# Per-parity DMA semaphores for the value and gate loads of the GLA stage

A Trainium2 kernel in raw Bass, reviewed for correctness before it was run.

## The reference

~~~python
import math
import jax
import jax.numpy as jnp
from jax import lax
import numpy as np
D_MODEL = 1024
BATCH = 1
SEQ = 128
DEPTH = 2
DEC_BATCH = 1
DEC_SEQ = 1024
PAST_LEN = 128
GRID_W = 64
N_EVEN = (DEPTH + 1) // 2
N_ODD = DEPTH // 2
ATT_WIDTH = D_MODEL // 2
POOL_WIDTH = D_MODEL - ATT_WIDTH
ATT_HEADS = 4
ATT_DH = ATT_WIDTH // (2 * ATT_HEADS)
ATT_DV = 2 * ATT_DH
Q_BLOCK = 128
ROPE_BASE = 10000.0
POOL_WINDOWS = (2, 4, 8, 16)
POOL_GROUP = POOL_WIDTH // len(POOL_WINDOWS)
GLA_HEADS = 4
GLA_DK_TOTAL = D_MODEL // 2
GLA_DV_TOTAL = D_MODEL
GLA_DK = GLA_DK_TOTAL // GLA_HEADS
GLA_DV = GLA_DV_TOTAL // GLA_HEADS
GATE_RANK = 16
GATE_TEMP = 16.0
CHUNK = 64
ODD_IN = 2 * GLA_DK_TOTAL + 2 * GLA_DV_TOTAL + 2 * GATE_RANK
FFN_HIDDEN = ((8 * D_MODEL + 3 * 256 - 1) // (3 * 256)) * 256
EPS = 1e-6
kernel_name = "hybrid_diffattn_pool_gla_prefix_dit_step"
F32 = jnp.float32
def rmsnorm(x, g):
    xf = x.astype(F32)
    y = xf * lax.rsqrt(jnp.mean(xf * xf, axis=-1, keepdims=True) + EPS)
    return (y * g.astype(F32)).astype(x.dtype)
def adaln(cvec, w, b):
    mod = jax.nn.silu(cvec) @ w + b
    return jnp.split(mod, 6, axis=-1)
def modulate(h, shift, scale):
    return h * (1 + scale) + shift
def axial_rope(x, rows, cols):
    half = ATT_DH // 2
    inv = 1.0 / (ROPE_BASE ** (jnp.arange(0, half, 2, dtype=F32) / half))
    def rot(xh, pos):
        ang = pos[:, None] * inv[None, :]
        ang = jnp.concatenate([ang, ang], axis=-1)
        cos = jnp.cos(ang)[None, :, None, None, :].astype(x.dtype)
        sin = jnp.sin(ang)[None, :, None, None, :].astype(x.dtype)
        x1, x2 = jnp.split(xh, 2, axis=-1)
        return xh * cos + jnp.concatenate([-x2, x1], axis=-1) * sin
    return jnp.concatenate([rot(x[..., :half], rows), rot(x[..., half:], cols)], axis=-1)
def diff_lambda(lam_p, layer):
    lp = lam_p.astype(F32)
    lam_init = 0.8 - 0.6 * math.exp(-0.3 * layer)
    lam = jnp.exp(jnp.sum(lp[0] * lp[1])) - jnp.exp(jnp.sum(lp[2] * lp[3])) + lam_init
    return lam, lam_init
def diff_attention(q, k, v, lam):
    B, Tq = q.shape[0], q.shape[1]
    nb = Tq // Q_BLOCK
    qb = q.reshape(B, nb, Q_BLOCK, ATT_HEADS, 2, ATT_DH).transpose(1, 0, 2, 3, 4, 5)
    scale = ATT_DH ** -0.5
    def one_block(qblk):
        s = jnp.einsum('bqhad,bkhad->bhaqk', qblk, k).astype(F32) * scale
        p = jax.nn.softmax(s, axis=-1)
        a = p[:, :, 0] - lam * p[:, :, 1]
        return jnp.einsum('bhqk,bkhv->bqhv', a.astype(v.dtype), v)
    o = lax.map(one_block, qb)
    return o.transpose(1, 0, 2, 3, 4).reshape(B, Tq, ATT_HEADS, ATT_DV)
def multiscale_pool(u, w_pool, pool_scale):
    B, T, C = u.shape
    cs = jnp.concatenate([jnp.zeros((B, 1, C), F32), jnp.cumsum(u.astype(F32), axis=1)], axis=1)
    t = jnp.arange(T)
    outs = []
    for g, w in enumerate(POOL_WINDOWS):
        lo = jnp.clip(t - w // 2, 0, T)
        hi = jnp.clip(t - w // 2 + w, 0, T)
        csg = cs[..., g * POOL_GROUP:(g + 1) * POOL_GROUP]
        cnt = (hi - lo).astype(F32)[None, :, None]
        ug = u[..., g * POOL_GROUP:(g + 1) * POOL_GROUP].astype(F32)
        y = (csg[:, hi] - csg[:, lo]) / cnt - ug
        outs.append(jnp.einsum('btc,cd->btd', y.astype(u.dtype), w_pool[g]))
    return jnp.concatenate(outs, axis=-1) * pool_scale
def even_project(h, w_in):
    B, T, _ = h.shape
    q, k, v, u = jnp.split(h @ w_in, [ATT_WIDTH, 2 * ATT_WIDTH, 3 * ATT_WIDTH], axis=-1)
    q = q.reshape(B, T, ATT_HEADS, 2, ATT_DH)
    k = k.reshape(B, T, ATT_HEADS, 2, ATT_DH)
    v = v.reshape(B, T, ATT_HEADS, ATT_DV)
    return q, k, v, u
def even_output(o, u, lam_init, subln_g, w_pool, pool_scale, w_out):
    B, T = o.shape[0], o.shape[1]
    o = rmsnorm(o, subln_g.reshape(ATT_HEADS, ATT_DV)) * (1.0 - lam_init)
    p = multiscale_pool(u, w_pool, pool_scale)
    return jnp.concatenate([o.reshape(B, T, ATT_WIDTH).astype(p.dtype), p], axis=-1) @ w_out
def gla_chunked(q, k, v, g, s0):
    B, T = q.shape[0], q.shape[1]
    N = T // CHUNK
    def r(a):
        return a.reshape(B, N, CHUNK, GLA_HEADS, a.shape[-1])
    q, k, v, g = r(q), r(k), r(v), r(g)
    b = jnp.cumsum(g, axis=2)
    b_last = b[:, :, -1]
    q_t = q * jnp.exp(b)
    k_t = k * jnp.exp(-b)
    k_end = k * jnp.exp(b_last[:, :, None] - b)
    mask = jnp.tril(jnp.ones((CHUNK, CHUNK), dtype=bool))
    A = jnp.where(mask, jnp.einsum('bnihd,bnjhd->bnhij', q_t, k_t), 0.0)
    o_intra = jnp.einsum('bnhij,bnjhv->bnihv', A, v)
    kv_chunk = jnp.einsum('bnjhd,bnjhv->bnhdv', k_end, v)
    def step(S, xs):
        qc, decay, kv = xs
        o = jnp.einsum('bihd,bhdv->bihv', qc, S)
        return S * decay[..., None] + kv, o
    S, o_inter = lax.scan(step, s0, (q_t.transpose(1, 0, 2, 3, 4),
                                     jnp.exp(b_last).transpose(1, 0, 2, 3),
                                     kv_chunk.transpose(1, 0, 2, 3, 4)))
    o = o_intra + o_inter.transpose(1, 0, 2, 3, 4)
    return o.reshape(B, T, GLA_HEADS, GLA_DV), S
def gla_project(h, w_in, w_gate_up, b_gate):
    B, T, _ = h.shape
    q, k, v, r, gd = jnp.split(h @ w_in, [GLA_DK_TOTAL, 2 * GLA_DK_TOTAL,
                                         2 * GLA_DK_TOTAL + GLA_DV_TOTAL,
                                         2 * GLA_DK_TOTAL + 2 * GLA_DV_TOTAL], axis=-1)
    q = q.reshape(B, T, GLA_HEADS, GLA_DK).astype(F32) * (GLA_DK ** -0.5)
    k = k.reshape(B, T, GLA_HEADS, GLA_DK).astype(F32)
    v = v.reshape(B, T, GLA_HEADS, GLA_DV).astype(F32)
    gates = []
    for d in range(2):
        logit = gd[..., d * GATE_RANK:(d + 1) * GATE_RANK] @ w_gate_up[d] + b_gate[d]
        gates.append((jax.nn.log_sigmoid(logit.astype(F32)) / GATE_TEMP).reshape(B, T, GLA_HEADS, GLA_DK))
    return q, k, v, r, gates
def gla_bidir(q, k, v, gates, s_f0, s_b0):
    o_f, s_f = gla_chunked(q, k, v, gates[0], s_f0)
    fl = lambda a: jnp.flip(a, axis=1)
    o_b, s_b = gla_chunked(fl(q), fl(k), fl(v), fl(gates[1]), s_b0)
    return o_f + fl(o_b), jnp.stack([s_f, s_b], axis=1)
def gla_output(o, r, norm_g, w_out):
    B, T = o.shape[0], o.shape[1]
    o = rmsnorm(o, norm_g.reshape(GLA_HEADS, GLA_DV)).reshape(B, T, GLA_DV_TOTAL).astype(r.dtype)
    return (o * jax.nn.silu(r)) @ w_out
def swiglu(h, w_in, w_out):
    a, b = jnp.split(h @ w_in, 2, axis=-1)
    return (jax.nn.silu(a) * b) @ w_out
def setup_inputs(seed: int = 0) -> dict:
    key = jax.random.key(seed)
    ks = jax.random.split(key, 32)
    def nrm(k, shape, scale):
        return jax.random.normal(k, shape, F32) * scale
    D = D_MODEL
    return {
        "x_prompt": nrm(ks[0], (BATCH, SEQ, D), 1.0),
        "x_sample": nrm(ks[1], (DEC_BATCH, DEC_SEQ, D), 1.0),
        "c": nrm(ks[2], (DEC_BATCH, D), 1.0),
        "cache_attn_k": nrm(ks[3], (DEC_BATCH, N_EVEN, PAST_LEN, ATT_HEADS, 2, ATT_DH), 1.0),
        "cache_attn_v": nrm(ks[4], (DEC_BATCH, N_EVEN, PAST_LEN, ATT_HEADS, ATT_DV), 1.0),
        "state_gla": nrm(ks[5], (DEC_BATCH, N_ODD, 2, GLA_HEADS, GLA_DK, GLA_DV), 0.5),
        "c_ctx": nrm(ks[6], (D,), 1.0),
        "norm1_g": 1.0 + nrm(ks[7], (DEPTH, D), 0.05),
        "norm2_g": 1.0 + nrm(ks[8], (DEPTH, D), 0.05),
        "w_mod": nrm(ks[9], (DEPTH, D, 6 * D), 0.5 * D ** -0.5),
        "b_mod": nrm(ks[10], (DEPTH, 6 * D), 0.02),
        "w_in_even": nrm(ks[11], (N_EVEN, D, 3 * ATT_WIDTH + POOL_WIDTH), D ** -0.5),
        "lam_params": nrm(ks[12], (N_EVEN, 4, ATT_DH), 0.1),
        "subln_g": 1.0 + nrm(ks[13], (N_EVEN, ATT_WIDTH), 0.05),
        "w_pool": nrm(ks[14], (N_EVEN, len(POOL_WINDOWS), POOL_GROUP, POOL_GROUP), POOL_GROUP ** -0.5),
        "pool_scale": 1.0 + nrm(ks[15], (N_EVEN, POOL_WIDTH), 0.1),
        "w_out_even": nrm(ks[16], (N_EVEN, D, D), D ** -0.5),
        "w_in_odd": nrm(ks[17], (N_ODD, D, ODD_IN), D ** -0.5),
        "w_gate_up": nrm(ks[18], (N_ODD, 2, GATE_RANK, GLA_DK_TOTAL), GATE_RANK ** -0.5),
        "b_gate": nrm(ks[19], (N_ODD, 2, GLA_DK_TOTAL), 0.1),
        "gla_norm_g": 1.0 + nrm(ks[20], (N_ODD, GLA_DV_TOTAL), 0.05),
        "w_out_odd": nrm(ks[21], (N_ODD, GLA_DV_TOTAL, D), GLA_DV_TOTAL ** -0.5),
        "w_ffn_in": nrm(ks[22], (DEPTH, D, 2 * FFN_HIDDEN), D ** -0.5),
        "w_ffn_out": nrm(ks[23], (DEPTH, FFN_HIDDEN, D), FFN_HIDDEN ** -0.5),
        "final_g": 1.0 + nrm(ks[24], (D,), 0.05),
    }
def reference(x_prompt, x_sample, c, cache_attn_k, cache_attn_v, state_gla, c_ctx,
              norm1_g, norm2_g, w_mod, b_mod, w_in_even, lam_params, subln_g, w_pool,
              pool_scale, w_out_even, w_in_odd, w_gate_up, b_gate, gla_norm_g, w_out_odd,
              w_ffn_in, w_ffn_out, final_g):
    xp, xs = x_prompt, x_sample
    Bp = xp.shape[0]
    n_lat = xs.shape[1]
    n_rows = n_lat // GRID_W
    rows = jnp.repeat(jnp.arange(n_rows, dtype=F32), GRID_W)
    cols = jnp.tile(jnp.arange(GRID_W, dtype=F32), n_rows)
    ks_new, vs_new, ss_new = [], [], []
    for l in range(DEPTH):
        m_ctx = adaln(c_ctx, w_mod[l], b_mod[l])
        m_lat = [m[:, None, :] for m in adaln(c, w_mod[l], b_mod[l])]
        hp = modulate(rmsnorm(xp, norm1_g[l]), m_ctx[0], m_ctx[1])
        hs = modulate(rmsnorm(xs, norm1_g[l]), m_lat[0], m_lat[1])
        i = l // 2
        if l % 2 == 0:
            lam, lam_init = diff_lambda(lam_params[i], l)
            q, k, v, u = even_project(hp, w_in_even[i])
            o = diff_attention(q, k, v, lam)
            out_p = even_output(o, u, lam_init, subln_g[i], w_pool[i], pool_scale[i], w_out_even[i])
            ks_new.append(k)
            vs_new.append(v)
            q, k, v, u = even_project(hs, w_in_even[i])
            q = axial_rope(q, rows, cols)
            k = axial_rope(k, rows, cols)
            k_all = jnp.concatenate([k, cache_attn_k[:, i].astype(k.dtype)], axis=1)
            v_all = jnp.concatenate([v, cache_attn_v[:, i].astype(v.dtype)], axis=1)
            o = diff_attention(q, k_all, v_all, lam)
            out_s = even_output(o, u, lam_init, subln_g[i], w_pool[i], pool_scale[i], w_out_even[i])
        else:
            q, k, v, r, gates = gla_project(hp, w_in_odd[i], w_gate_up[i], b_gate[i])
            z0 = jnp.zeros((Bp, GLA_HEADS, GLA_DK, GLA_DV), F32)
            o, s_ctx = gla_bidir(q, k, v, gates, z0, z0)
            out_p = gla_output(o, r, gla_norm_g[i], w_out_odd[i])
            ss_new.append(s_ctx)
            q, k, v, r, gates = gla_project(hs, w_in_odd[i], w_gate_up[i], b_gate[i])
            st = state_gla[:, i].astype(F32)
            o, _ = gla_bidir(q, k, v, gates, st[:, 0], st[:, 1])
            out_s = gla_output(o, r, gla_norm_g[i], w_out_odd[i])
        xp = xp + m_ctx[2] * out_p
        xs = xs + m_lat[2] * out_s
        hp = modulate(rmsnorm(xp, norm2_g[l]), m_ctx[3], m_ctx[4])
        hs = modulate(rmsnorm(xs, norm2_g[l]), m_lat[3], m_lat[4])
        xp = xp + m_ctx[5] * swiglu(hp, w_ffn_in[l], w_ffn_out[l])
        xs = xs + m_lat[5] * swiglu(hs, w_ffn_in[l], w_ffn_out[l])
    y_prompt = rmsnorm(xp, final_g)
    y_sample = rmsnorm(xs, final_g)
    new_attn_k = jnp.stack(ks_new, axis=1)
    new_attn_v = jnp.stack(vs_new, axis=1)
    new_gla_state = jnp.stack(ss_new, axis=1)
    return (y_prompt, y_sample, new_attn_k, new_attn_v, new_gla_state)
_drawn_inputs = setup_inputs
def setup_inputs(seed=0):
    import zlib
    import numpy as np
    out = dict(_drawn_inputs(seed))
    spreads = {}
    factors = {'cache_attn_k': 5.096,
     'cache_attn_v': 4.338,
     'state_gla': 8.0,
     'lam_params': 3.79,
     'subln_g': 3.496,
     'pool_scale': 2.696,
     'gla_norm_g': 5.919,
     'norm2_g': 2.883}
    for name, (base, spread) in spreads.items():
        noise = np.random.default_rng([zlib.crc32(name.encode()), seed]).standard_normal(out[name].shape)
        drawn = base * np.exp(spread * noise) if base else spread * noise
        out[name] = jnp.asarray(drawn.astype(out[name].dtype))
    for name, factor in factors.items():
        out[name] = (out[name] * factor).astype(out[name].dtype)
    return out
~~~

## The kernel before

This version failed with a semaphore race:

~~~text
SemaphoreRace: PE (I-10984) waits for semaphore $143 s7_v_in >= 16, which can be met by SP (I-9847) (incremented it to 16) and also by SP (I-9855) (incremented it to 32): on hardware the wait may pass after either.
~~~

Parts that the change does not touch are left out, as marked.

~~~python
from contextlib import ExitStack
from functools import partial
import concourse.bass as bass
from concourse import mybir
F32 = mybir.dt.float32
F32R = mybir.dt.float32r
U32 = mybir.dt.uint32
ALU = mybir.AluOpType
ACT = mybir.ActivationFunctionType
AX_X = mybir.AxisListType.X
P = 128
D = 1024
KT = D // P
CTX = 128
LAT = 1024
T = CTX + LAT
NC = 3
CW = T // NC
EPS = 1e-6
HEADS = 4
HIDDEN = 2816
FFN_PAIRS = HIDDEN // (2 * P)
LAM_INIT = 0.2
DH = 64
WINDOWS = (2, 4, 8, 16)
GCH = 64
NCHUNK = T // GCH
NT = T // P
GATE_TEMP = 16.0
DK_SCALE = float(P) ** -0.5
SHIFT1, SCALE1, GATE1, SHIFT2, SCALE2, GATE2 = range(6)
PAD = 8
PADW = PAD + CTX + 2 * PAD + LAT + PAD
EVEN_TILES = 16
U0, Q0, K0, V0 = 0, 4, 8, 12
MOD_FIRST = 2 * KT
ODD_TILES = 24
GLA_TILES = 8
# ... lines 39 to 49 left out
def build(nc, inp, out):
# ... lines 51 to 53 left out
    XB = 4 * KT * T
    C0 = 6656
    HH0, HL0, X0, W0 = C0, C0 + XB, C0 + 2 * XB, C0 + 3 * XB
    END = nc.sbuf_usable_end - base
# ... lines 58 to 88 left out
    hl = at("hl", [P, KT, T], F32R, HL0)
    hh_f32 = at("hh_f32", [P, KT, T], F32, HH0)
    hl_f32 = at("hl_f32", [P, KT, T], F32, HL0)
    x = at("x", [P, KT, T], F32, X0)
    O_OFF = [HH0 + 8 * T * h for h in range(HEADS)]
# ... lines 94 to 98 left out
    xs_dram = nc.dram_tensor("x_spill", [P, KT, T], F32, kind="Internal").ap()
    gla_dram = nc.dram_tensor("gla_spill", [GLA_TILES * HEADS, P, T], F32, kind="Internal").ap()
    nstage = [0]
    semaphores = []
    def stage():
# ... lines 104 to 106 left out
        psum = s.enter_context(nc.psum_tensor(f"ps{k}", [P, 8, 512], F32))
        def sem(name):
            semaphores.append(nc.alloc_semaphore(f"s{k}_{name}"))
# ... lines 110 to 125 left out
    class ModulationBeside:
        SEGS = 4
        def __init__(self, sem, k, ps, offset, m0, per_pair, scales=()):
            self.m0, self.per_pair, self.scales = m0, per_pair, scales
            self.wmt = [at(f"wmt{k}_{j}", [P, D], F32, offset + j * 4 * D) for j in range(2)]
            self.silu_row = at(f"silu_row{k}", [P, 2, D], F32, offset + 8 * D)
            self.part = at(f"mpart{k}", [P, 4, 2, self.SEGS], F32, offset + 16 * D)
            self.acc = at(f"macc{k}", [P, 4, 2], F32, offset + 16 * D + 128)
            assert per_pair <= 4 and offset + 16 * D + 160 <= END, (offset + 16 * D + 160, END)
# ... lines 135 to 153 left out
        def multiply(self, dve, i, t):
# ... lines 155 to 161 left out
            for v in range(2):
                wait(dve, self.wmt_used, i, 2 * n, 2 * t + v)
                for g in range(self.SEGS):
                    seg = slice(g * w, (g + 1) * w)
                    last = dve.scalar_tensor_tensor(out=self.unused[:, 0, seg], in0=self.wmt[t % 2][:, seg], scalar=1.0,
                                                    in1=self.silu_row[:, v, seg], op0=ALU.mult, op1=ALU.mult,
                                                    accum_out=self.part[:, t, v, g:g + 1])
                last.then_inc(self.wmt_used, 1)
        def take(self, dve, i):
            n = self.per_pair
            wait(dve, self.wmt_used, i, 2 * n, 2 * n)
            dve.tensor_reduce(self.acc[:, 0:n], self.part[:, 0:n], AX_X, ALU.add).then_inc(self.summed_up, 1)
            wait(dve, self.summed_up, i, 1, 1)
            dve.tensor_tensor(mod_flat[:, bass.ds(i * n + self.m0, n)], self.acc[:, 0:n],
# ... lines 176 to 182 left out
    def modulation():
        s, sem, ps, k = stage()
        SL = 6
        NM = 2 * SL
# ... lines 187 to 257 left out
    HALF = KT // 2
    halves = [slice(0, HALF), slice(HALF, KT)]
    class Norm:
        order = range(KT)
        bytes = 4 * T
        def __init__(self, sem, k, ps, offset, n, layer=None, shift=None, spill=False, final=None):
# ... lines 264 to 266 left out
            self.bank = [ps[:, 6 + c % 2, 0:CW] for c in range(NC)]
            self.sq = [hh_f32[:, :, cs[c]] for c in range(NC)]
            self.xn = [hl_f32[:, :, cs[c]] for c in range(NC)]
            self.squared = [sem(f"squared{c}") for c in range(NC)]
# ... lines 271 to 398 left out
    def projection(w_dram, n_tiles, w_off, result=None, spill=None, residual=None, extra=None, pooling=False,
                   prepare=None, mods=None):
        s, sem, ps, k = stage()
        with s:
            WB = 4 * D
# ... lines 404 to 603 left out
    def ffn(layer, norm):
        s, sem, ps, k = stage()
        with s:
# ... lines 607 to 625 left out
            N = FFN_PAIRS
# ... lines 627 to 748 left out
    def attention(qkvu, w_off):
        s, sem, ps, k = stage()
        KALL = T + CTX
        UN = NT
        UNITS = HEADS * UN
        KB = NT
        with s:
# ... lines 756 to 817 left out
            BLOCKS = (range(0, 4), range(4, 8), range(8, 9))
# ... lines 819 to 1160 left out
    def odd_projection(w_dram):
        s, sem, ps, k = stage()
        TILES = 6
        PAIRS = 3 * HEADS
        NB = 4
        QK, V, R = range(3)
        GROUPS = [range(2 * g, min(2 * g + 2, NT)) for g in range((NT + 1) // 2)]
        with s:
            WB = 4 * D
# ... lines 1170 to 1199 left out
            COPIES = 2 * NC + len(GROUPS)
            PARTS = 4 * NC + len(GROUPS)
            V_DONE = 2 * NC + len(GROUPS)
# ... lines 1203 to 1363 left out
                    mm.then_inc(extra_mm, 1)
                for p in range(PAIRS):
                    if p % 3 == V:
                        by_token(p)
                    else:
                        by_feature(p)
            @block.vector
            def _(dve):
                def beside(p, t):
                    mods.multiply(dve, p, t)
                def gate_sums(h):
                    dve.wait_ge(soft_step, 3 * h + 3)
                    if h == 0:
                        dve.wait_ge(small_in, 32)
                    dve.scalar_tensor_tensor(out=z[:], in0=z[:], scalar=0.0, in1=soft[:], op0=ALU.min,
                                             op1=ALU.subtract).then_inc(gate_sum, 1)
                    dve.wait_ge(gate_sum, h + 1)
                    need(dve, sums_out, 32 * h)
                    dve.tensor_tensor_scan(decay_sum[:, 0], scan_mask[:], z[:, 0], 0.0, ALU.mult, ALU.add).then_inc(scanned, 1)
                    dve.tensor_tensor_scan(decay_sum[:, 1, ::-1], scan_mask[:], z[:, 1, ::-1], 0.0, ALU.mult,
                                           ALU.add).then_inc(scanned, 1)
                ahead.vector(dve)
                ahead.all_ready(dve)
                for c in range(NC):
                    dve.wait_ge(extra_mm, c + 1)
                    dve.tensor_copy(gd[:, cs[c]], ps[0:DH, 7 - c % 2, 0:CW]).then_inc(extra_out, 1)
                for p in range(PAIRS):
                    h, kind = divmod(p, 3)
                    if kind == QK:
                        for j in range(2):
                            need(dve, tile_out[j], 16 * p)
                            for c in range(NC):
                                dve.wait_ge(used_part, PARTS * h + NC * j + c + 1)
                                dve.tensor_copy(turn[:, j, cs[c]], ps[:, NC * j + c, 0:CW]).then_inc(copied, 1)
                            beside(p, j)
                    elif kind == V:
                        for j in range(2):
                            dve.wait_ge(tile_out[j], 16 * p)
                        for g, tiles in enumerate(GROUPS):
                            dve.wait_ge(used_part, PARTS * h + 2 * NC + g + 1)
                            dve.tensor_copy(turn_flat[:, 4 * P * g:4 * P * g + 2 * P * len(tiles)],
                                            ps[:, g, 0:2 * P * len(tiles)]).then_inc(copied, 1)
                            if g == 1:
                                gate_sums(h)
                            elif g == 2:
                                beside(p, 0)
                        beside(p, 1)
                    else:
                        beside(p, 0)
                        beside(p, 1)
                    mods.take(dve, p)
                mods.finish(dve, PAIRS)
    def gla():
        s, sem, ps, k = stage()
        TB = 4 * T
        OC = 2 * P
        NPAIR = NCHUNK // 2
        KVS = 2 * NPAIR
        with s:
            tile_at = lambda name, n, shape, dtype=F32: at(f"{name}{k}", shape, dtype, HH0 + n * TB)
            pair_of = lambda name, n: tile_at(name, n, [P, 2, T])
            q_t = [pair_of("q_t0", 6), pair_of("q_t1", 16)]
            k_end_tok = [tile_at("k_end_tok0", 14, [P, 2, NT, P]), tile_at("k_end_tok1", 18, [P, 2, NT, P])]
            k_t = pair_of("k_t", 20)
            qk = pair_of("qk", 22)
            sums = pair_of("sums", 24)
            v_tok = [tile_at("v_tok0", 26, [P, NT, OC]), tile_at("v_tok1", 28, [P, NT, OC])]
            a_t = [tile_at("a_t0", 30, [P, NT, P]), tile_at("a_t1", 31, [P, NT, P])]
            state = [tile_at(f"state{d}", 32 + 4 * d, [P, NCHUNK, OC]) for d in range(2)]
            o_tok = [tile_at("o_tok0", 40, [P, NT, OC]), tile_at("o_tok1", 42, [P, NT, OC])]
            o = HH0 + 44 * TB
            start = at(f"start{k}", [P, 2, OC], F32, o)
            decay = [at(f"decay{k}_{r}", [P, 2, NCHUNK], F32, o + 8 * OC + 160 * r) for r in range(2)]
            o += 8 * OC + 320
            ss = [at(f"ss{k}_{r}", [P, NT], F32, o + 64 * r) for r in range(2)]
            rstd = at(f"rstd{k}", [P, NT], F32, o + 128)
            half = at(f"half{k}", [P, NT], F32, o + 192)
            assert o + 256 <= END, (o, END)
            twice = mask_gla[:, 0:1]
            strict = mask_gla[:, 1:2]
            qk_in, sums_in, v_in, r_in, start_in = (sem("qk_in"), sem("sums_in"), sem("v_in"), sem("r_in"), sem("start_in"))
            masked = sem("masked")
            shrunk, decayed, grown = sem("shrunk"), sem("decayed"), sem("grown")
            q_ready, k_ready, k_end_ready = sem("q_ready"), sem("k_ready"), sem("k_end_ready")
            a_done, a_out = sem("a_done"), sem("a_out")
            k_end_turned, k_end_out = sem("k_end_turned"), sem("k_end_out")
            started, kv_done, stepped, states_out = sem("started"), sem("kv_done"), sem("stepped"), sem("states_out")
            o_done, o_out, squared, rooted, normed = sem("o_done"), sem("o_out"), sem("squared"), sem("rooted"), sem("normed")
            o_turned, finished, high, low = sem("o_turned"), sem("finished"), sem("high"), sem("low")
            KV_BANKS = ((0, 1), (2, 3))
            pair_order = [list(range(NPAIR)), [0] + list(range(NPAIR - 1, 0, -1))]
            chunk_of = lambda ap: ap.rearrange("p (n c) -> p n c", c=GCH)
            BLOCKS = (range(0, 4), range(4, 8), range(8, 9))
            ROUNDS = 2 * len(BLOCKS)
            updates, count, latest, made = [], 0, [0, 0], {}
            for n in range(KVS):
                d, q = n % 2, pair_order[n % 2][n // 2]
                first, second = (2 * q, 2 * q + 1) if d == 0 else (2 * q + 1, 2 * q)
                if n < 2:
                    todo = [(None, first, second), (second, second, first)]
                else:
                    todo = [(m, m, m + 1 if d == 0 else m - 1) for m in (first, second)
                            if 2 <= (m + 1 if d == 0 else m - 1) < NCHUNK]
                group = []
                for src, m, dst in todo:
                    group.append((d, src, m, dst, latest[d]))
                    count += 1
                    latest[d] = count
                    made.setdefault((d, dst), count)
                updates.append(group)
            STEPS = count
            after = [sum(len(g) for g in updates[:n + 1]) for n in range(KVS)]
            inter = [[(d, c) for d in range(2) for c in (2 * t, 2 * t + 1) if (d, c) not in ((0, 0), (1, 1))] for t in range(NT)]
            needs = [max(made.get(dc, 0) for dc in inter[t]) for t in range(NT)]
            o_order = sorted(range(NT), key=lambda t: needs[t])
            o_place = {t: i for i, t in enumerate(o_order)}
            first_pair = lambda t: next(n for n in range(KVS) if after[n] >= needs[t])
            beside = {n: [] for n in range(KVS + 1)}
            for r in range(ROUNDS):
                beside[4 + r].append(("a", r))
                beside[10 + r].append(("o", r))
                beside[min(14 + r, KVS)].append(("k", r))
            for t in o_order:
                beside[min(max(first_pair(t) + 2, 10), KVS)].append(("out", t))
            def need(eng, semaphore, n):
                if n > 0:
                    eng.wait_ge(semaphore, n)
            line = [("a", 0, r) for r in range(ROUNDS)] + [("k", 0, r) for r in range(ROUNDS)]
            for h in range(HEADS):
                for n in range(KVS + 1):
                    for what, r in beside[n]:
                        if what in "ak" and h + 1 < HEADS:
                            line.append((what, h + 1, r))
                        elif what == "o" and h >= 1:
                            line.append((what, h - 1, r))
            line += [("o", HEADS - 1, r) for r in range(ROUNDS)]
            place = {v: i for i, v in enumerate(line)}
            def bank_of(what, h, r):
                return 4 + place[what, h, r] % 2
            def bank_free(pe, what, h, r):
                n = place[what, h, r] - 2
                if n >= 0:
                    before, g, q = line[n]
                    pe.wait_ge({"a": a_out, "k": k_end_out, "o": finished}[before], ROUNDS * g + q + 1)
            block = s.enter_context(nc.Block())
            @block.sync
            def _(sp):
                def part(h, j):
                    return gla_dram[GLA_TILES * h + j:GLA_TILES * h + j + 2].rearrange("m p t -> p m t")
                def loads(h):
                    if h >= 1:
                        sp.wait_ge(decayed, 2 * h)
                        sp.wait_ge(grown, 2 * h)
                    sp.dma_start(sums[:], part(h, 6)).then_inc(sums_in, 16)
                    if h >= 1:
                        sp.wait_ge(q_ready, 2 * h)
                        sp.wait_ge(k_ready, 2 * h)
                    sp.dma_start(qk[:], part(h, 0)).then_inc(qk_in, 16)
                    need(sp, o_done, NT * (h - 1))
                    sp.dma_start(v_tok[h % 2][:].rearrange("p t n -> p (t n)").rearrange("p (m t) -> p m t", m=2),
                                 part(h, 2)).then_inc(v_in, 16)
                def silu_r(h):
                    if h == HEADS - 1:
                        sp.wait_ge(o_done, NT * h)
                    sp.dma_start(hh_f32[:, 2 * h:2 * h + 2], part(h, 4)).then_inc(r_in, 16)
                def starts(h):
                    need(sp, started, 2 * h)
                    sp.dma_start(start[:], inp["state"][:, h].rearrange("d p n -> p d n")).then_inc(start_in, 16)
                loads(0)
                starts(0)
                for h in range(HEADS):
                    if h + 1 < HEADS:
                        loads(h + 1)
                    sp.wait_ge(stepped, STEPS * h + after[1])
                    for d in range(2):
                        sp.dma_start(out["new_state"][d, h], state[d][:, d]).then_inc(states_out, 16)
                    if h + 1 < HEADS:
                        starts(h + 1)
                    silu_r(h)
                sp.wait_ge(states_out, 32 * HEADS)
            @block.scalar
            def _(act):
                def exps(h):
                    act.wait_ge(sums_in, 16 * (h + 1))
                    need(act, k_end_turned, ROUNDS * h)
                    for d in range(2):
                        act.activation(k_t[:, d], sums[:, d], ACT.Exp, scale=-1.0 / GATE_TEMP).then_inc(shrunk, 1)
                    for d in range(2):
                        last = chunk_of(sums[:, d])[:, :, GCH - 1:GCH] if d == 0 else chunk_of(sums[:, d])[:, :, 0:1]
                        need(act, stepped, STEPS * (h - 1))
                        act.activation(decay[h % 2][:, d].unsqueeze(2), last, ACT.Exp, scale=1.0 / GATE_TEMP).then_inc(decayed, 1)
                    need(act, o_done, NT * (h - 1))
                    for d in range(2):
                        act.activation(q_t[h % 2][:, d], sums[:, d], ACT.Exp, scale=1.0 / GATE_TEMP).then_inc(grown, 1)
                def begin(h):
                    act.wait_ge(start_in, 16 * (h + 1))
                    need(act, o_done, NT * h)
                    act.activation(state[0][:, 2], start[:, 0], ACT.Copy).then_inc(started, 1)
                    act.activation(state[1][:, NCHUNK - 1], start[:, 1], ACT.Copy).then_inc(started, 1)
                def keys_out(h, r):
                    d, blocks = r // len(BLOCKS), BLOCKS[r % len(BLOCKS)]
                    act.wait_ge(k_end_turned, ROUNDS * h + r + 1)
                    if r == 0:
                        need(act, kv_done, KVS * (h - 1))
                    act.activation(k_end_tok[h % 2][:, d, blocks.start:blocks.stop],
                                   ps[:, bank_of("k", h, r), 0:P * len(blocks)].rearrange("p (b n) -> p b n", n=P),
                                   ACT.Copy).then_inc(k_end_out, 1)
                def out_of_psum(h, t):
                    n = NT * h + o_place[t]
                    src, dst = ps[:, 6 + n % 2, 0:OC], o_tok[h % 2][:, t]
                    act.wait_ge(o_done, n + 1)
                    if h >= 2:
                        act.wait_ge(o_turned, ROUNDS * (h - 1))
                        act.wait_ge(rooted, 4 * (h - 1))
                    act.activation(dst, src, ACT.Square, accum_out=ss[h % 2][:, t:t + 1]).then_inc(squared, 1)
                    act.wait_ge(squared, n + 1)
                    act.activation(dst, src, ACT.Copy).then_inc(o_out, 1)
                def normalise(h):
                    act.wait_ge(rooted, 4 * h + 4)
                    act.wait_ge(o_out, NT * (h + 1))
                    for t in range(NT):
                        act.activation(o_tok[h % 2][:, t], o_tok[h % 2][:, t], ACT.Copy, scale=rstd[:, t:t + 1]).then_inc(normed, 1)
                def split_high(h, j):
                    act.wait_ge(finished, ROUNDS * h + len(BLOCKS) * (j + 1))
                    act.activation(hh[:, 2 * h + j], hl_f32[:, 2 * h + j], ACT.Copy).then_inc(high, 1)
                exps(0)
                for r in range(ROUNDS):
                    keys_out(0, r)
                for h in range(HEADS):
                    begin(h)
                    if h + 1 < HEADS:
                        exps(h + 1)
                    if h >= 1:
                        normalise(h - 1)
                    for n in range(KVS + 1):
                        for what, r in beside[n]:
                            if what == "k" and h + 1 < HEADS:
                                keys_out(h + 1, r)
                            elif what == "out":
                                out_of_psum(h, r)
                            elif what == "o" and h >= 1 and r % len(BLOCKS) == len(BLOCKS) - 1:
                                split_high(h - 1, r // len(BLOCKS))
                last = HEADS - 1
                normalise(last)
                for j in range(2):
                    split_high(last, j)
            @block.gpsimd
            def _(pool):
                def keys(h, d):
                    pool.wait_ge(qk_in, 16 * (h + 1))
                    pool.wait_ge(shrunk, 2 * h + d + 1)
                    pool.tensor_tensor(k_t[:, d], qk[:, 1], k_t[:, d], ALU.mult).then_inc(k_ready, 1)
                def keys_at_end(h, d):
                    pool.wait_ge(a_done, ROUNDS * h + len(BLOCKS) * (d + 1))
                    pool.wait_ge(decayed, 2 * h + 2)
                    pool.tensor_tensor(chunk_of(k_t[:, d]), chunk_of(k_t[:, d]),
                                       decay[h % 2][:, d].unsqueeze(2).broadcast_to([P, NCHUNK, GCH]),
                                       ALU.mult).then_inc(k_end_ready, 1)
                def root(h):
                    n = 4 * h
                    pool.wait_ge(squared, NT * (h + 1))
                    need(pool, normed, NT * h)
                    pool.tensor_scalar(rstd[:], ss[h % 2][:], DK_SCALE * DK_SCALE / OC, EPS, ALU.mult, ALU.add).then_inc(rooted, 1)
                    pool.wait_ge(rooted, n + 1)
                    pool.tensor_tensor(rstd[:], rstd[:], half[:], ALU.pow).then_inc(rooted, 1)
                    pool.wait_ge(rooted, n + 2)
                    pool.tensor_scalar(rstd[:], rstd[:], DK_SCALE, None, ALU.mult).then_inc(rooted, 2)
                def split_low(h, j):
                    pool.wait_ge(high, 2 * h + j + 1)
                    pool.tensor_tensor(hl[:, 2 * h + j], hl_f32[:, 2 * h + j], hh[:, 2 * h + j].bitcast(F32),
                                       ALU.subtract).then_inc(low, 1)
                pool.memset(half[:], -0.5)
                for d in range(2):
                    keys(0, d)
                for d in range(2):
                    keys_at_end(0, d)
                for h in range(HEADS):
                    if h + 1 < HEADS:
                        keys(h + 1, 0)
                    if h >= 1:
                        root(h - 1)
                    if h + 1 < HEADS:
                        keys(h + 1, 1)
                        for d in range(2):
                            keys_at_end(h + 1, d)
                    if h >= 1:
                        for j in range(2):
                            split_low(h - 1, j)
                root(HEADS - 1)
                for j in range(2):
                    split_low(HEADS - 1, j)
            @block.vector
            def _(dve):
                def queries(h, d):
                    dve.wait_ge(qk_in, 16 * (h + 1))
                    dve.wait_ge(grown, 2 * h + d + 1)
                    dve.tensor_tensor(q_t[h % 2][:, d], qk[:, 0], q_t[h % 2][:, d], ALU.mult).then_inc(q_ready, 1)
                def scores_out(h, r):
                    d, blocks = r // len(BLOCKS), BLOCKS[r % len(BLOCKS)]
                    w = len(blocks)
                    src = ps[:, bank_of("a", h, r), 0:P * w].rearrange("p (b n) -> p b n", n=P)
                    dst = a_t[h % 2][:, blocks.start:blocks.stop]
                    dve.wait_ge(a_done, ROUNDS * h + r + 1)
                    if d == 0:
                        if r == 0:
                            need(dve, o_done, NT * (h - 1))
                        dve.tensor_tensor(dst, src, twice.broadcast_to([P, w, P]), ALU.mult).then_inc(a_out, 1)
                    else:
                        dve.wait_ge(a_out, ROUNDS * h + r - len(BLOCKS) + 1)
                        dve.copy_predicated(dst, strict.bitcast(U32).broadcast_to([P, w, P]), src).then_inc(a_out, 1)
                def step(h, n):
                    dve.wait_ge(kv_done, KVS * h + n + 1)
                    for d, src, chunk, dst, before in updates[n]:
                        kv = ps[:, KV_BANKS[n % 2][chunk % 2], 0:OC]
                        if dst == d:
                            need(dve, states_out, 32 * h)
                        elif h >= 1:
                            dve.wait_ge(o_done, NT * (h - 1) + o_place[dst // 2] + 1)
                        if src is None:
                            dve.tensor_scalar(state[d][:, dst], kv, 1.0, None, ALU.mult).then_inc(stepped, 1)
                        else:
                            if before:
                                dve.wait_ge(stepped, STEPS * h + before)
                            if src in (2, NCHUNK - 1):
                                dve.wait_ge(started, 2 * h + d + 1)
                            dve.scalar_tensor_tensor(out=state[d][:, dst], in0=state[d][:, src],
                                                     scalar=decay[h % 2][:, d, chunk:chunk + 1], in1=kv,
                                                     op0=ALU.mult, op1=ALU.add).then_inc(stepped, 1)
                def finish(h, r):
                    j, blocks = r // len(BLOCKS), BLOCKS[r % len(BLOCKS)]
                    cols = slice(P * blocks.start, P * blocks.stop)
                    dve.wait_ge(o_turned, ROUNDS * h + r + 1)
                    if r == 0:
                        dve.wait_ge(r_in, 16 * (h + 1))
                    dve.scalar_tensor_tensor(out=hl_f32[:, 2 * h + j, cols], in0=ps[:, bank_of("o", h, r), 0:P * len(blocks)],
                                             scalar=vnorm[:, 2 * h + j:2 * h + j + 1], in1=hh_f32[:, 2 * h + j, cols],
                                             op0=ALU.mult, op1=ALU.mult).then_inc(finished, 1)
                dve.tensor_tensor(a_t[1][:, 0], mask_gla[:, 0], mask_gla[:, 1], ALU.mult).then_inc(masked, 1)
                dve.wait_ge(masked, 1)
                dve.tensor_tensor(mask_gla[:, 0], mask_gla[:, 0], a_t[1][:, 0], ALU.add).then_inc(masked, 1)
                dve.tensor_tensor(mask_gla[:, 1], mask_gla[:, 1], a_t[1][:, 0], ALU.subtract).then_inc(masked, 1)
                for d in range(2):
                    queries(0, d)
                dve.wait_ge(masked, 3)
                for r in range(ROUNDS):
                    scores_out(0, r)
                for h in range(HEADS):
                    dve.wait_ge(decayed, 2 * h + 2)
                    for n in range(KVS + 1):
                        if n < KVS:
                            step(h, n)
                        if n in (1, 2) and h + 1 < HEADS:
                            queries(h + 1, n - 1)
                        for what, r in beside[n]:
                            if what == "a" and h + 1 < HEADS:
                                scores_out(h + 1, r)
                            elif what == "o" and h >= 1:
                                finish(h - 1, r)
                for r in range(ROUNDS):
                    finish(HEADS - 1, r)
            @block.tensor
            def _(pe):
                def scores(h, r):
                    d, blocks = r // len(BLOCKS), BLOCKS[r % len(BLOCKS)]
                    if r % len(BLOCKS) == 0:
                        pe.wait_ge(q_ready, 2 * h + d + 1)
                        pe.wait_ge(k_ready, 2 * h + d + 1)
                    bank_free(pe, "a", h, r)
                    for i, t in enumerate(blocks):
                        tok = slice(t * P, (t + 1) * P)
                        mm = pe.matmul(ps[:, bank_of("a", h, r), i * P:(i + 1) * P], k_t[:, d, tok], q_t[h % 2][:, d, tok],
                                       start=True, stop=True)
                    mm.then_inc(a_done, 1)
                def turn_keys(h, r):
                    d, blocks = r // len(BLOCKS), BLOCKS[r % len(BLOCKS)]
                    if r % len(BLOCKS) == 0:
                        pe.wait_ge(k_end_ready, 2 * h + d + 1)
                    bank_free(pe, "k", h, r)
                    for i, t in enumerate(blocks):
                        mm = pe.transpose(ps[:, bank_of("k", h, r), i * P:(i + 1) * P], k_t[:, d, t * P:(t + 1) * P], ident[:])
                    mm.then_inc(k_end_turned, 1)
                def products(h, n):
                    d, q = n % 2, pair_order[n % 2][n // 2]
                    if n == 0:
                        pe.wait_ge(v_in, 16 * (h + 1))
                    if n < 2:
                        pe.wait_ge(k_end_out, ROUNDS * h + len(BLOCKS) * (n + 1))
                    need(pe, stepped, STEPS * h + after[n - 2] if n >= 2 else STEPS * (h - 1) + after[KVS - 2 + n])
                    for e in range(2):
                        rows = slice(e * GCH, (e + 1) * GCH)
                        mm = pe.matmul(ps[:, KV_BANKS[n % 2][e], 0:OC], k_end_tok[h % 2][rows, d, q], v_tok[h % 2][rows, q],
                                       start=True, stop=True)
                    mm.then_inc(kv_done, 1)
                def outputs(h, t):
                    n = NT * h + o_place[t]
                    if o_place[t] == 0:
                        pe.wait_ge(a_out, ROUNDS * (h + 1))
                    if needs[t]:
                        pe.wait_ge(stepped, STEPS * h + needs[t])
                    if t in (1, NT - 1):
                        pe.wait_ge(started, 2 * h + 2)
                    need(pe, o_out, n - 1)
                    bank = 6 + n % 2
                    pe.matmul(ps[:, bank, 0:OC], a_t[h % 2][:, t], v_tok[h % 2][:, t], start=True, stop=False, skip_group_check=True)
                    for d, c in inter[t]:
                        rows = slice(c % 2 * GCH, (c % 2 + 1) * GCH)
                        mm = pe.matmul(ps[rows, bank, 0:OC], q_t[h % 2][:, d, c * GCH:(c + 1) * GCH], state[d][:, c],
                                       start=False, stop=(d, c) == inter[t][-1], skip_group_check=True)
                    mm.then_inc(o_done, 1)
                def turn_outputs(h, r):
                    j, blocks = r // len(BLOCKS), BLOCKS[r % len(BLOCKS)]
                    if r == 0:
                        pe.wait_ge(normed, NT * (h + 1))
                    bank_free(pe, "o", h, r)
                    for i, t in enumerate(blocks):
                        mm = pe.transpose(ps[:, bank_of("o", h, r), i * P:(i + 1) * P], o_tok[h % 2][:, t, j * P:(j + 1) * P], ident[:])
                    mm.then_inc(o_turned, 1)
                for r in range(ROUNDS):
                    scores(0, r)
                for r in range(ROUNDS):
                    turn_keys(0, r)
                for h in range(HEADS):
                    for n in range(KVS + 1):
                        if n < KVS:
                            products(h, n)
                        for what, r in beside[n]:
                            if what == "a" and h + 1 < HEADS:
                                scores(h + 1, r)
                            elif what == "k" and h + 1 < HEADS:
                                turn_keys(h + 1, r)
                            elif what == "o" and h >= 1:
                                turn_outputs(h - 1, r)
                            elif what == "out":
                                outputs(h, r)
                for r in range(ROUNDS):
                    turn_outputs(HEADS - 1, r)
    QK0 = X0
    WQ = X0 + 4 * EVEN_TILES * T
    qkvu = at("qkvu", [P, EVEN_TILES, T], F32, QK0)
    modulation()
    projection(inp["w_in_even"], EVEN_TILES, WQ, result=qkvu, pooling=True,
               prepare=partial(Norm, n=0, layer=0, shift=SHIFT1), mods=(2 * KT, 4, (1,)))
    attention(qkvu, WQ)
    projection(inp["w_out_even"], KT, W0, residual=(inp["x"], 0, GATE1),
               prepare=partial(Attended), mods=(6 * KT, 4, (2,)))
    ffn(0, norm=dict(n=1, layer=0, shift=SHIFT2))
    recycle()
    odd_projection(inp["w_in_odd"])
    gla()
    projection(inp["w_out_odd"], KT, W0, residual=(xs_dram, 1, GATE1),
               prepare=partial(Ready), mods=(11 * KT, 2))
    ffn(1, norm=dict(n=3, layer=1, shift=SHIFT2))
    final_norm(4, out["y"])
    ctx.close()
def layout(a):
    import numpy as np
    def cols(v):
        v = np.asarray(v)
        return np.moveaxis(v.reshape(*v.shape[:-1], v.shape[-1] // P, P), -1, 0)
    def tiles(w):
        kk, n = w.shape
        return w.reshape(kk // P, P, n // P, P).transpose(2, 1, 0, 3).reshape(n // P, P, kk)
    f = lambda v: np.ascontiguousarray(v, dtype=np.float32)
    x_t = np.concatenate([a["x_prompt"][0], a["x_sample"][0]], axis=0)
    r = {"x": x_t.T.reshape(KT, P, T).transpose(1, 0, 2)}
# ... lines 1829 to 1890 left out
_OUTS = {"y": (P, KT, T), "new_k": (HEADS, P, CTX), "new_v": (HEADS, P, CTX), "new_state": (2, HEADS, P, 2 * P)}
def kernel(**inputs):
# ... lines 1893 to 1897 left out
    for name, v in layout({n: _np.asarray(v) for n, v in inputs.items()}).items():
        arrays[f"in_{name}_dram"] = v
        inp[name] = nc.dram_tensor(f"in_{name}_dram", v.shape, F32, kind="ExternalInput").ap()
    for name, shape in _OUTS.items():
        out[name] = nc.dram_tensor(f"out_{name}_dram", shape, F32, kind="ExternalOutput").ap()
# ... lines 1903 to 1910 left out
~~~

## The change

The GLA stage loads each head's values one head ahead into two alternating buffers, and loads the silu gate of each head while the previous head's output is still being finished. The change gives each parity of head its own completion semaphore for these two load streams, so a wait counts only the loads of its own parity. The waits on PE and DVE are rescaled to `16 * (h // 2 + 1)`. Buffers, addresses and arithmetic stay as they were.

~~~diff
--- before.py
+++ after.py
@@ -1440,9 +1440,10 @@
             half = at(f"half{k}", [P, NT], F32, o + 192)
             assert o + 256 <= END, (o, END)
             twice = mask_gla[:, 0:1]
             strict = mask_gla[:, 1:2]
-            qk_in, sums_in, v_in, r_in, start_in = (sem("qk_in"), sem("sums_in"), sem("v_in"), sem("r_in"), sem("start_in"))
+            qk_in, sums_in, v_in, r_in, start_in = (sem("qk_in"), sem("sums_in"), [sem(f"v_in{r}") for r in range(2)],
+                                                  [sem(f"r_in{r}") for r in range(2)], sem("start_in"))
             masked = sem("masked")
             shrunk, decayed, grown = sem("shrunk"), sem("decayed"), sem("grown")
             q_ready, k_ready, k_end_ready = sem("q_ready"), sem("k_ready"), sem("k_end_ready")
             a_done, a_out = sem("a_done"), sem("a_out")
@@ -1520,13 +1521,13 @@
                         sp.wait_ge(k_ready, 2 * h)
                     sp.dma_start(qk[:], part(h, 0)).then_inc(qk_in, 16)
                     need(sp, o_done, NT * (h - 1))
                     sp.dma_start(v_tok[h % 2][:].rearrange("p t n -> p (t n)").rearrange("p (m t) -> p m t", m=2),
-                                 part(h, 2)).then_inc(v_in, 16)
+                                 part(h, 2)).then_inc(v_in[h % 2], 16)
                 def silu_r(h):
                     if h == HEADS - 1:
                         sp.wait_ge(o_done, NT * h)
-                    sp.dma_start(hh_f32[:, 2 * h:2 * h + 2], part(h, 4)).then_inc(r_in, 16)
+                    sp.dma_start(hh_f32[:, 2 * h:2 * h + 2], part(h, 4)).then_inc(r_in[h % 2], 16)
                 def starts(h):
                     need(sp, started, 2 * h)
                     sp.dma_start(start[:], inp["state"][:, h].rearrange("d p n -> p d n")).then_inc(start_in, 16)
                 loads(0)
@@ -1693,9 +1694,9 @@
                     j, blocks = r // len(BLOCKS), BLOCKS[r % len(BLOCKS)]
                     cols = slice(P * blocks.start, P * blocks.stop)
                     dve.wait_ge(o_turned, ROUNDS * h + r + 1)
                     if r == 0:
-                        dve.wait_ge(r_in, 16 * (h + 1))
+                        dve.wait_ge(r_in[h % 2], 16 * (h // 2 + 1))
                     dve.scalar_tensor_tensor(out=hl_f32[:, 2 * h + j, cols], in0=ps[:, bank_of("o", h, r), 0:P * len(blocks)],
                                              scalar=vnorm[:, 2 * h + j:2 * h + j + 1], in1=hh_f32[:, 2 * h + j, cols],
                                              op0=ALU.mult, op1=ALU.mult).then_inc(finished, 1)
                 dve.tensor_tensor(a_t[1][:, 0], mask_gla[:, 0], mask_gla[:, 1], ALU.mult).then_inc(masked, 1)
@@ -1744,9 +1745,9 @@
                     mm.then_inc(k_end_turned, 1)
                 def products(h, n):
                     d, q = n % 2, pair_order[n % 2][n // 2]
                     if n == 0:
-                        pe.wait_ge(v_in, 16 * (h + 1))
+                        pe.wait_ge(v_in[h % 2], 16 * (h // 2 + 1))
                     if n < 2:
                         pe.wait_ge(k_end_out, ROUNDS * h + len(BLOCKS) * (n + 1))
                     need(pe, stepped, STEPS * h + after[n - 2] if n >= 2 else STEPS * (h - 1) + after[KVS - 2 + n])
                     for e in range(2):
~~~

## The check

The check is the build for the chip, then a run in the instruction-level simulator with its race detector on. The run must end, and the outputs must be finite and agree with the reference within bounds. The ways it can end:

A. it passes
B. a data race: two accesses to the same memory (SBUF, PSUM or DRAM) that nothing orders, a PSUM bank conflict among them
C. a semaphore race: a wait that different increments can meet, or an increment or clear that is not ordered with a wait and can change what the wait sees
D. deadlock or hang: instructions wait on each other for ever, whether the build finds the cycle, the simulator stops, or the run times out
E. NaN or inf turns up in an output or on the way
F. wrong values: finite, but they differ from the reference by more than the check allows
G. a read of memory that was never written or still holds another tile's data, or an access out of bounds
H. the build refuses the kernel: no space, an operand or instruction that the hardware rules do not allow, or a check of the builder such as low-precision accumulation
I. the chip stops the program with an error

## The review, before the run

**Counts of the new semaphores.** `v_in[0]` is raised by heads 0 and 2, and `v_in[1]` by heads 1 and 3. PE waits for 16, 16, 32, 32, which is `16 * (h // 2 + 1)`. `r_in` follows the same counts. The visible uses of both are one `then_inc` and one wait, and all four lines were changed.

**Can a wait still be met by another load? `v_in`.** Load 2 is the next user of `v_in[0]`. SP issues it after `need(sp, o_done, NT * (h - 1))`, which is `o_done >= 9`. PE raises `o_done` only in `outputs(0, t)`, after its wait in `products(0, 0)`. Load 3 needs `o_done >= 18`, which lies after `products(1, 0)`. At most one load per semaphore is pending. The same wait protects `v_tok[h % 2]` from being overwritten.

**`r_in`.** `silu_r(2)` follows `sp.wait_ge(stepped, STEPS * h + after[1])`, with STEPS = 34 and after[1] = 4, so 72. DVE reaches 72 in its loop h=2. Its wait in `finish(0, 0)` sits in loop h=1 at n=10. `silu_r(3)` needs 106, in loop h=3, after `finish(1, 0)` in loop h=2. Ordered.

**The DMA semaphores left single.**
- `sums_in`: the next load waits for `decayed` and `grown` at 2h, which ACT raises after its own wait.
- `qk_in`: DVE and Pool both wait on it; the next load needs `q_ready` and `k_ready` at 2h, so both have passed.
- `start_in`: `need(sp, started, 2 * h)` follows ACT's wait.
- `states_out`: two DMAs are pending, but the DVE waits are 32h and need both. The next pair follows `stepped >= 34h + 4`, which lies after those waits.

**Buffers.**
- `k_t`: `exps(h)` overwrites it after `k_end_turned >= 6h`. Pool scales it in place only after the `a_done` of that direction.
- `decay[h % 2]`: rewritten after `stepped >= 34(h-1)`, when head h-2 has been read. Pool's reads are covered through `k_end_turned`.
- `q_t`, `a_t`: rewritten after `o_done >= 9(h-1)`. `k_end_tok`: after `kv_done >= 18(h-1)`.
- `q_t0` lies on hh tiles 6 and 7. `silu_r(3)` waits for `o_done >= 27`, when head 2 has finished with it.
- `k_end_tok0` lies on hl tiles 6 and 7. `finish(3)` follows PE's `o_turned`, which comes after `products(2)`.
- `state`: slot d waits for `states_out`, and the others wait for the `o_done` of `o_place[dst // 2]`. Slots 2 and 17 are refilled by `begin(h)` after `o_done >= 9h`.
- `o_tok`, `ss`, `rstd`: protected by `o_turned`, `rooted` and `normed`.

**PSUM.** Banks 0–3 are reused after `stepped` of product n-2, across the head boundary too. Banks 4 and 5 follow `line`, and `bank_free` waits for the consumer two places back. PE, ACT and DVE all walk the same `beside` lists. Banks 6 and 7 need `o_out >= n - 1`. No bank has PE and a reader in it together. The first output matmul covers all 128 rows with `start=True`, so the partial-row matmuls accumulate on set bits.

**Deadlock.** In loop h, ACT's `exps(h+1)` needs only the completion of earlier heads, `k_end_turned` of head h and SP's `loads(h+1)`. That load needs the queries and keys of head h, made one loop earlier. Tile 1 is ready at pair 17, so its output runs at n=18, which `range(KVS + 1)` includes. SP gives `starts(h+1)` and `silu_r(h)` before anyone needs them. No cycle found.

**Numerics.** Values are unchanged. The doubled diagonal, the backward chunk order, the prompt's final state in slot d and the DK_SCALE placement all agree with the reference.

**Build.** The change takes two more semaphores. The Trainium skill's main page, "Trainium Kernel Development and Optimization", gives 256 per core. The old `v_in` was number 143 and later stages allocate more. The remaining margin cannot be read from the shown lines, but two is a small addition.

**Least trusted place.** The rest of `gla()` after `products(0, 0)`, and the stages behind it, may not have been simulated since the heads were overlapped; the earlier report came at that wait. The reading above closes what is visible in `gla()`.

A 0.80, B 0.05, C 0.05, D 0.02, E 0.01, F 0.03, G 0.01, H 0.02, I 0.01

Forecast: A

## The result

The version passed the check. It also gave the right result on a Trainium2 chip.

## Why

**What the earlier run decides.** The version before stopped with PE waiting for `s7_v_in >= 16`, met by one SP increment to 16 or another to 32. The code shows how. SP runs `loads(0)`, `starts(0)` and then `loads(1)`. In `loads(1)` the line `need(sp, o_done, NT * (h - 1))` asks for 9 × 0 = 0, so it gives no wait.

The other waits in `loads(1)` are on `decayed`, `grown`, `q_ready` and `k_ready` of head 0. None of them follows PE's wait in `products(0, 0)`. Two value loads could therefore be pending on one semaphore. The Trainium skill's page "DMA: Bandwidth & Descriptors" says why that matters: a DMA's 16 arrives in parts from up to 16 engines, so two loads in flight can together reach 16 before either has fully landed.

**Values after the change.** `v_in[h % 2]` gives heads 0 and 1 different counters. Head 2 is the next to use `v_in[0]`, and its load waits for `o_done >= 9`. PE raises `o_done` only in `outputs`, which follows `pe.wait_ge(v_in[h % 2], 16 * (h // 2 + 1))` of head 0 in PE's program order. Head 3 waits for `o_done >= 18`, which follows head 1's wait in the same way. So one load at most is pending per counter. The same wait keeps `v_tok[h % 2]` from being overwritten while it is still read.

**Gates.** By the same reading, the single `r_in` was exposed too. `silu_r(1)` follows `stepped >= 34 + 4 = 38`, which DVE reaches at n=1 of loop h=1. DVE waits on `r_in` for head 0 only in `finish(0, 0)`, at n=10 of that loop. Nothing orders `silu_r(1)` after that wait. A version with only `v_in` split was not run.

With two counters, `silu_r(2)` shares with `silu_r(0)`. It needs `stepped >= 72`, reached in loop h=2, after `finish(0, 0)`. `silu_r(3)` needs 106, reached in loop h=3, after `finish(1, 0)`.

**Counts.** Heads 0 to 3 wait for 16, 16, 32 and 32, and each counter receives 16 twice. Every visible increment and wait of the two names was changed.

**Small slips (not run).**
- Keeping `16 * (h + 1)` on PE would make head 1 wait for 32 on `v_in[1]`. PE would stand in `products(1, 0)`. The second 16 comes from `loads(3)`. SP, earlier in its own order, would stand at `stepped >= 38`, which needs products of head 1. Neither could go on.
- A constant 16 would let head 2 pass on head 0's old count and read `v_tok[0]` while its new load is in flight.
- Dropping the `o_done` wait in `loads` would let `loads(2)` overwrite `v_tok[0]` while head 0 can still be reading it. The semaphore race would not come back by that alone: before `loads(2)` SP has passed `stepped >= 4`, and before `loads(3)` `stepped >= 38`, which DVE reaches after `kv_done` of products that follow PE's earlier wait on the same counter.

**Semaphores left single.** `sums_in`, `qk_in` and `start_in` hold because the next load waits for results made after every earlier wait. `states_out` has two DMAs pending at once, but its waits are multiples of 32 and need both, and the next pair is issued after `stepped >= 34h + 4`, which lies past DVE's waits for the pair before.

**Not settled.** The earlier report proves only the `v_in` race. The order of the other buffers in `gla()` rests on reading plus one clean run.

## On a chip

The race report names the two loads with the values they left, 16 and 32, and says that on hardware the wait may pass after either; on trn2 an increment arrives in parts, as the page "DMA: Bandwidth & Descriptors" of the Trainium skill describes. Here a run on a Trainium2 chip also gave the right result, though one right result would not by itself exclude a rare order.

## The review in hindsight

The forecast was right. The deciding step was asking whether a later load could still meet an earlier wait, and closing it with numbers: `o_done >= 9` and `>= 18` for the values, `stepped >= 72` and `>= 106` for the gates. Going through the single semaphores `sums_in`, `qk_in`, `start_in` and `states_out` in the same way closed the likeliest place for a second report of the same kind.

One real gap: the review never worked out why the old form failed. It did not say that `need(sp, o_done, NT * (h - 1))` is empty at h=1, nor that the single `r_in` was open by the same argument, with 38 steps reached at n=1 and the wait only at n=10. That would have shown why both streams needed the split. The worry about later parts of `gla()` not having been simulated was fair, and the pass settles it for this run.

## What to carry to other kernels

When a DMA stream runs one load ahead, give each load that can be in flight its own completion semaphore, and rescale the waits to the loads of that semaphore alone. It is then enough that the next load on the same semaphore is issued after something that every engine waiting on it does past its earlier wait; evaluate that guard at the first trips, where it may come to zero. After one semaphore is reported, test every other load stream in the block with the same question.
